# A change to a kernel

A Trainium2 kernel in raw Bass. Each change is traced through the code before it is run; then its result is given, and at the end why.

## The inputs

From the reference program:

~~~python
D_MODEL = 1024
BATCH = 1
SEQ = 1024
DEPTH = 1
DEC_BATCH = 8
DEC_SEQ = 4
PAST_LEN = 1024
PAGE_SIZE = 128
POOL_WIDTH = D_MODEL // 2
POOL_WINDOWS = (2, 4, 8, 16)
POOL_GROUP = POOL_WIDTH // len(POOL_WINDOWS)
POOL_HIST = max(POOL_WINDOWS) - 1
ATTN_WIDTH = D_MODEL - POOL_WIDTH
HEAD_DIM = 64
N_HEADS = ATTN_WIDTH // HEAD_DIM
IDX_HEADS = 4
IDX_DIM = 64
TOPK_MAX = 256
Q_BLOCK = 128
D_FF = 4 * D_MODEL
NORM_EPS = 1e-6
NEG_INF = -1e30
IN_SPLITS = (POOL_WIDTH, ATTN_WIDTH, ATTN_WIDTH, ATTN_WIDTH,
             IDX_HEADS * IDX_DIM, IDX_DIM, IDX_HEADS)
IN_WIDTH = sum(IN_SPLITS)
kernel_name = 'hymba_pool_dsa_hybrid_step'
_drawn_inputs = setup_inputs
def setup_inputs(seed: int = 0) -> dict:
    key = jax.random.key(seed)
    ks = jax.random.split(key, 20)
    n_pages = PAST_LEN // PAGE_SIZE
    n_used = DEC_BATCH * n_pages
    n_pool = (n_used * 5) // 4
    f32 = jnp.float32
    nrm = lambda k, s, sc=1.0: jax.random.normal(k, s, f32) * sc
    page_table = jax.random.permutation(ks[7], n_pool)[:n_used].reshape(DEC_BATCH, n_pages).astype(jnp.int32)
    return {
        'x_prompt': nrm(ks[0], (BATCH, SEQ, D_MODEL)),
        'x_sample': nrm(ks[1], (DEC_BATCH, DEC_SEQ, D_MODEL)),
        'cache_k': nrm(ks[2], (DEPTH, n_pool, PAGE_SIZE, N_HEADS, HEAD_DIM)),
        'cache_v': nrm(ks[3], (DEPTH, n_pool, PAGE_SIZE, N_HEADS, HEAD_DIM)),
        'cache_kidx': nrm(ks[4], (DEPTH, n_pool, PAGE_SIZE, IDX_DIM)),
        'state_pool': nrm(ks[5], (DEPTH, DEC_BATCH, POOL_HIST, POOL_WIDTH)),
        'page_table': page_table,
        'ln1': 1.0 + nrm(ks[8], (DEPTH, D_MODEL), 0.1),
        'w_in': nrm(ks[9], (DEPTH, D_MODEL, IN_WIDTH), D_MODEL ** -0.5),
        'w_pool': nrm(ks[10], (DEPTH, len(POOL_WINDOWS), POOL_GROUP, POOL_GROUP), POOL_GROUP ** -0.5),
        'pool_scale': 1.0 + nrm(ks[11], (DEPTH, POOL_WIDTH), 0.1),
        'w_out': nrm(ks[12], (DEPTH, D_MODEL, D_MODEL), D_MODEL ** -0.5),
        'ln2': 1.0 + nrm(ks[13], (DEPTH, D_MODEL), 0.1),
        'w_ff1': nrm(ks[14], (DEPTH, D_MODEL, D_FF), D_MODEL ** -0.5),
        'w_ff2': nrm(ks[15], (DEPTH, D_FF, D_MODEL), D_FF ** -0.5),
        'ln_f': 1.0 + nrm(ks[16], (D_MODEL,), 0.1),
    }
def setup_inputs(seed=0):
    import zlib
    import numpy as np
    out = dict(_drawn_inputs(seed))
    spreads = {}
    factors = {}
    for name, (base, spread) in spreads.items():
        noise = np.random.default_rng([zlib.crc32(name.encode()), seed]).standard_normal(out[name].shape)
        drawn = base * np.exp(spread * noise) if base else spread * noise
        out[name] = __import__('jax').numpy.asarray(drawn.astype(out[name].dtype))
    for name, factor in factors.items():
        out[name] = (out[name] * factor).astype(out[name].dtype)
    return out
~~~

## The kernel

This version passes the check below. Parts that the changes do not touch are left out, as marked.

~~~python
import concourse.bass as bass
from concourse import mybir
from contextlib import ExitStack
def hymba_pool_dsa_step(nc, x_prompt, x_sample, cache_k, cache_v, cache_kidx, state_pool, page_table,
                        ln1, w_in, w_pool, pool_scale, w_out, ln2, w_ff1, w_ff2, ln_f,
                        y_prompt, y_sample, k_prompt, v_prompt, kidx_prompt, pool_prompt,
                        k_sample, v_sample, kidx_sample, pool_sample):
    F = mybir.dt.float32
    R = mybir.dt.float32r
    I = mybir.dt.int32
    BF = mybir.dt.bfloat16
    U8 = mybir.dt.uint8
    ALU = mybir.AluOpType
    ACT = mybir.ActivationFunctionType
    P = 128
    NP, D = x_prompt.shape[1], x_prompt.shape[2]
    NB, TS = x_sample.shape[0], x_sample.shape[1]
    NS = NB * TS
    T = NP + NS
    KC = D // P
    H, DH = cache_k.shape[3], cache_k.shape[4]
    PAGE = cache_k.shape[2]
    NPG = page_table.shape[1]
    NPOOL = cache_k.shape[1]
    DI = cache_kidx.shape[3]
    AW = H * DH
    PW = state_pool.shape[3]
    HIST = state_pool.shape[2]
    IH = (w_in.shape[2] - PW - 3 * AW - DI) // (DI + 1)
# ... lines 30 to 32 left out
    TOPK = min(256, NP // 4)
    NT = NP // P + 1
    QB = NP // P
    TG = [(0, 384), (384, 384), (768, T - 768)]
    TB = [(0, 4), (4, 8), (8, 9)]
    rows = [P] * (NT - 1) + [NS]
    SK = NPG * PAGE + NS
    G = 2
    BG = NB // G
    PS = 4
    HQ = H * TS
    first_ranked = TOPK // P
# ... lines 45 to 48 left out
    ND = NR - NA
# ... lines 50 to 54 left out
    N_QI, N_KI, N_U, N_V, N_K, N_Q = 0, 2, 3, 3 + C4, 3 + 2 * C4, 3 + 3 * C4
    N_OUT = 3 + 4 * C4
    N_FF = N_OUT + KC
    FG = 4
# ... lines 59 to 72 left out
    kip_o = kidx_prompt[0, 0].rearrange("(t p) d -> p t d", p=P)
    ks_o = k_sample[0].rearrange("b t h d -> (b t) (h d)")
    vs_o = v_sample[0].rearrange("b t h d -> (b t) (h d)")
    kis_o = kidx_sample[0].rearrange("b t d -> (b t) d")
# ... lines 77 to 80 left out
    with ctx:
        base = (nc.sbuf_base + 31) // 32 * 32
        def at(name, off, shape, dt):
            return nc.alloc_sbuf_tensor_at(name, shape, dt, offset=base + off, align_bytes=16)
        A_X = 0
        A_Q = A_X + 2 * KC * T * 4
        A_K = A_Q + C4 * T * 4
        A_V = A_K + C4 * T * 4
        A_M = A_V + NT * AW * 4
        A_T = A_M + (moff[QB] + T) * 4
# ... lines 91 to 105 left out
        qiT = at("qiT", A_Q, [P, 3, T], F)
        qT = at("qT", A_Q, [P, C4, T], F)
        kT = at("kT", A_K, [P, C4, T], F)
        kidx_rows = at("kidx_rows", A_K, [P, NB, NPG, DI], F)
# ... lines 110 to 112 left out
        srel = at("srel", A_V, [P, SK], F)
        zqi = at("zqi", A_V + SK * 4, [P, 2, IH, NB * (NS + TS)], F)
        A_KT = A_V + (SK + 2 * IH * NB * (NS + TS)) * 4
        kidxT = at("kidxT", A_KT, [P, 2, NPG // 2 * PAGE], F)
        qswap = at("qswap", A_KT + NPG * PAGE * 4, [P, IH // 2, NS], F)
        hrow = at("hrow", A_V, [P, NT, D], F)
        score = at("score", A_M, [P, moff[QB] + T], F)
        SO = moff[QB]
        chunk = at("chunk", A_Q, [P, 2, 16 + T], F)
# ... lines 122 to 128 stand in the diff
        A_U = A_R + 2 * NT * P * 4 + (16 + T) * 4
# ... lines 130 to 135 stand in the diff
        assert 3 * (16 + T) * 4 + SK * 2 + P * (QB - 1) * 2 <= C4 * T * 4
        cum = at("cum", A_R + 2 * NT * P * 4, [P, SK], F)
        eq = at("eq", A_U, [P, SK], BF)
        prob = at("prob", A_T, [P, 3, NP], F)
        probT = at("probT", A_T + 3 * NP * 4, [P, 2, NP], F)
        orow = at("orow", A_T + 5 * NP * 4, [P, 2, AW], F)
        PB = BG * AW * 4
        page = [at(f"page{i}", A_T + (KC * T * 4 - PB if i == 0 else PB * (i - 1)), [P, BG, AW], F) for i in range(PS)]
        assert 5 * NP * 4 + 2 * AW * 4 <= KC * T * 4 - PB and (PS - 1) * PB + C4 * NS * 4 <= KC * T * 4 - PB
        sampT = at("sampT", A_T + (PS - 1) * PB, [P, C4, NS], F)
        w_att = at("w_att", A_T, [P, C4, D], F)
        pageT = at("pageT", A_V, [P, 2, BG, C4, PAGE], F)
        assert 2 * PB <= (NT - 1) * AW * 4
        zq = at("zq", A_M, [P, C4, NB, H, TS], F)
# ... lines 150 to 179 left out
        wq = sm("wq", [P, NT, IH])
        ws = sm("ws", [P, 1])
# ... lines 182 to 205 left out
        bank = [ctx.enter_context(nc.psum_tensor(f"bank{b}", [P, 512], F)) for b in range(8)]
        plan, uses = {}, [0] * 8
        def take(name, b):
            plan[name] = (b, uses[b])
            uses[b] += 1
        for i, (a, b_) in enumerate(TB):
            for k in range(KC):
                take(("xT", 1, i, k), k)
        take("hist", 6)
        def plan_proj(n):
            for g in range(3):
                take(("proj", n, g), 3 * (n % 2) + g)
        def plan_rows(n):
            for i in range(3):
                take(("rows", n, i), 6 + i % 2)
# ... lines 221 to 226 stand in the diff
                for j in ranked[pair:pair + 2]:
# ... lines 228 to 239 stand in the diff
            if N_V < n <= N_Q:
                plan_rows(n - 1)
        for c in range(C4):
            for g in range(3):
                take(("pool", c, g), 3 * (c % 2) + g)
        heads = [(j, h) for j in range(QB) for h in range(H)]
        def n_half(j):
            return (P * (j + 1) + 511) // 512
        def plan_qk(i):
            j, h = heads[i]
            for hf in range(n_half(j)):
                take(("qk", i, hf), 2 * (i % 2) + hf)
        def plan_pt(i):
            for hf in range(n_half(heads[i][0])):
# ... lines 254 to 284 left out
        for i, (a, b_) in enumerate(TB):
# ... lines 286 to 291 left out
        for t in range(NT):
            for i in range(2):
                take(("yT", t, i), (2 * t + i) % 6)
        def sem(name):
            return ctx.enter_context(nc.semaphore(name))
        full = [sem(f"bank{b}_full") for b in range(8)]
        free = [sem(f"bank{b}_free") for b in range(8)]
        s_const, s_ident = sem("const_loaded"), sem("ident_made")
        s_x = [sem(f"x_loaded{t}") for t in range(NT)]
        s_sq = sem("squares_summed")
        s_ms = sem("mean_square")
        s_rt = sem("root")
        s_rs = sem("rstd_steps")
        s_xsc = sem("rows_scaled")
        s_hi = sem("norm_high")
# ... lines 307 to 313 stand in the diff
        s_relu = sem("score_relu")
        s_diag = sem("scores_causal")
        s_mask01 = sem("plain_masks")
        s_kl = sem("kidx_loaded")
        s_qsw = sem("queries_swapped")
        s_zqi = sem("zqi_made")
        s_sm = sem("sample_masked")
# ... lines 321 to 346 left out
        s_wqp = sem("head_weights_part")
# ... lines 348 to 357 left out
        def wait_full(eng, name):
            b, u = plan[name]
            eng.wait_ge(full[b], u + 1)
            return bank[b]
        def wait_evac(eng, name):
            b, u = plan[name]
            eng.wait_ge(free[b], u + 1)
        def begin(pe, name):
            b, u = plan[name]
            if u:
                pe.wait_ge(free[b], u)
            return bank[b]
        def fullof(name):
            return full[plan[name][0]]
        def freeof(name):
            return free[plan[name][0]]
        def w_load(sp, n):
            if n >= 2:
                sp.wait_ge(s_wlo, n - 1)
            dst = w_raw[n % 2][:, :].rearrange("p (k n) -> p k n", k=KC)
            if n < N_OUT:
                c0 = in_cols[n]
                w = min(P, w_in.shape[2] - c0)
                sp.dma_start(dst[:, :, 0:w], win[:, :, c0:c0 + w]).then_inc(s_w[n % 2], 16)
            else:
                c0 = P * (n - N_OUT)
                sp.dma_start(dst, wout[:, :, c0:c0 + P]).then_inc(s_w[n % 2], 16)
# ... lines 385 to 391 left out
        def _(sp):
            for t in range(NT):
                src = xp[t] if t < NT - 1 else xs_d
                sp.dma_start(xrow[0:rows[t], t, :], src).then_inc(s_x[t], 16)
# ... lines 396 to 398 left out
            def pages_in(dst, src, b, p, sem_):
                r = sp.value_load(pages[0:1, b * NPG + p:b * NPG + p + 1], min_val=0, max_val=NPOOL - 1)
                sp.dma_start(dst, src[bass.ds(r, 1)].rearrange("o t d -> (o t) d")).then_inc(sem_, 16)
# ... lines 402 to 408 left out
            def unit_load(i):
                src, g, p = (ck, cv)[i // (G * NPG)], i // NPG % G, i % NPG
                if i == 0:
                    sp.wait_ge(s_mask, NR)
                    sp.wait_ge(s_krow[0], 6 * 16)
                    sp.wait_ge(s_krow[1], 4 * 16)
# ... lines 415 to 431 left out
            for t in range(NT):
                src = xp[t] if t < NT - 1 else xs_d
                sp.dma_start(hrow[0:rows[t], t, :], src).then_inc(s_hx[t], 16)
            def up_load(s, i, n0, back):
                n = n0 + i
                sp.wait_ge(s_wlo, n - 1 + 8 * back)
                dst = w_raw[n % 2][:, :].rearrange("p (k n) -> p k n", k=KC)
                sp.dma_start(dst, wf1[s, i]).then_inc(s_w[n % 2], 16)
            def down_load(s, i, n0, back):
                n = n0 + i
                sp.wait_ge(s_wlo, n - 1 + 8 * back)
                dst = w_raw[n % 2][:, :].rearrange("p (k n) -> p k n", k=FG)
                sp.dma_start(dst, wf2[s, i]).then_inc(s_w[n % 2], 16)
# ... lines 445 to 454 left out
            for t in range(NT):
                sp.dma_start(hres[0:rows[t], t, :], h_spill[t, 0:rows[t]]).then_inc(s_yl[t], 16)
            sp.dma_start(lnf_row[:, :], ln_f.rearrange("(a n) -> a n", a=1).broadcast_to([P, D])).then_inc(s_lf, 16)
        @block.gpsimd
        def _(pool):
            def split(n, last_use):
# ... lines 461 to 465 left out
                nc.gpsimd.tensor_tensor(w_lo[n % 2][:, :], w_raw[n % 2][:, :], w_hi[n % 2][:, :].bitcast(F),
                                        ALU.subtract).then_inc(s_wlo, 1)
# ... lines 468 to 491 left out
            for i, j in enumerate(search):
                n = P * (j + 1) if j < QB else SK
                a_, b_ = (n - 2 * TOPK + 1, TOPK - 1) if i < ND else (2 * (n + 1 - 2 * TOPK), 2 * TOPK - n - 1)
                nc.gpsimd.memset(c_a[:, i:i + 1], float(a_)).then_inc(s_cst, 1)
                nc.gpsimd.memset(c_b[:, i:i + 1], float(b_)).then_inc(s_cst, 1)
# ... lines 497 to 503 left out
            nc.gpsimd.memset(w_raw[0][:, :].rearrange("p (k n) -> p k n", k=KC)[:, :, DI + IH:P], 0.0).then_inc(s_kwz, 1)
            pool.wait_ge(s_kwz, 1)
            proj_split(2)
            wait_full(pool, ("xT", 1, 2, KC - 1))
            for j in range(first_ranked):
                nc.gpsimd.memset(score[:, moff[j]:moff[j + 1]], 0.0).then_inc(s_mask01, 1)
            pool.wait_ge(s_mask01, first_ranked)
            for j in range(first_ranked):
                v = score[:, moff[j] + P * j:moff[j + 1]]
# ... lines 513 to 515 left out
            for g in range(3):
                wait_evac(pool, ("proj", 0, g))
                wait_evac(pool, ("proj", 1, g))
            pool.wait_ge(s_qsw, 2 * 16)
            pool.wait_ge(s_zqi, 1)
            zv = zqi[:, :, :, :].rearrange("p v (c u) (b s) -> p v c u b s", u=2, s=NS + TS)
            for u in range(2):
                for half, src in ((u, qiT[:, 0:2, NP:T]), (1 - u, qswap[:, :, :])):
                    r = slice(DI * half, DI * half + DI)
                    nc.gpsimd.tensor_copy(zv[r, half, :, u, :, 0:TS],
                                          src[r].rearrange("p c (b t) -> p c b t", b=NB)).then_inc(s_zqi, 1)
            pool.wait_ge(s_zqi, 5)
            proj_split(3)
            proj_split(4)
            for j in ranked:
                last = [x for x in scored if x[0] == j][-1]
                wait_evac(pool, ("score", j, last[1], last[2]))
                v = score[:, moff[j] + P * j:moff[j + 1]]
                nc.gpsimd.affine_select(out=v, in_=v, compare_op=ALU.is_ge, fill=NEG, base=0,
                                        pattern=[[-1, P]], channel_multiplier=1).then_inc(s_diag, 1)
            wait_evac(pool, ("ssum", 2))
            v = score[0:NS, SO + NPG * PAGE:SO + SK].rearrange("r (b t) -> r b t", b=NB)
            nc.gpsimd.affine_select(out=v, in_=v, compare_op=ALU.is_ge, fill=NEG, base=0,
                                    pattern=[[-TS, NB], [-1, TS]], channel_multiplier=1).then_inc(s_sm, 1)
            pool.wait_ge(s_sm, 1)
            nc.gpsimd.affine_select(out=v, in_=v, compare_op=ALU.is_ge, fill=NEG, base=TS - 1,
# ... lines 542 to 547 stand in the diff
                ins.then_inc(s_pw, 1)
                step[0] += 1
            def pool_part(c, i):
                src, es = chunk[:, c % 2, :], ext[:, c]
                cur, ecur = (src, es) if i == 0 else (pwork[(i - 1) % 2][:, :], ew[:, (i - 1) % 2])
                if i == 0:
                    if c == 0:
# ... lines 555 to 560 stand in the diff
                                              src[:, 16 + NP:16 + T].rearrange("p (b t) -> p b t", b=NB)))
                    pool.wait_ge(s_pw, step[0])
                if i <= c:
                    lag = 1 << i
                    dst, edst = pwork[i % 2][:, :], ew[:, i % 2]
                    did(nc.gpsimd.tensor_tensor(dst[:, 16:16 + NP], cur[:, 16:16 + NP], cur[:, 16 - lag:16 - lag + NP], ALU.add))
                    lo = 2 * lag - 1
                    did(nc.gpsimd.tensor_tensor(edst[:, :, lo:HIST + TS], ecur[:, :, lo:HIST + TS],
                                                ecur[:, :, lo - lag:HIST + TS - lag], ALU.add))
                else:
                    did(nc.gpsimd.tensor_tensor(cur[:, 16:32], cur[:, 16:32], rcnt[:, c, :], ALU.mult))
                    did(nc.gpsimd.tensor_copy(cur[:, 16 + NP:16 + T].rearrange("p (b t) -> p b t", b=NB),
                                              ecur[:, :, HIST:HIST + TS]))
                    pool.wait_ge(s_pw, step[0])
                    nc.gpsimd.tensor_tensor(pooled[:, c, :], cur[:, 16:16 + T], pooled[:, c, :],
                                            ALU.subtract).then_inc(s_pooled, 1)
# ... lines 577 to 587 left out
            for c in range(C4):
                for u in range(2):
                    nc.gpsimd.tensor_copy(zq[DH * u:DH * u + DH, c, :, 2 * c + u, :],
                                          qT[DH * u:DH * u + DH, c, NP:T].rearrange("p (b t) -> p b t", b=NB)).then_inc(s_zq, 1)
# ... lines 592 to 596 left out
            def ff_split(n, last_use):
# ... lines 598 to 601 left out
                nc.gpsimd.tensor_tensor(w_lo[n[0] % 2][:, :], w_raw[n[0] % 2][:, :],
                                        w_hi[n[0] % 2][:, :].bitcast(F), ALU.subtract).then_inc(s_wlo, 1)
# ... lines 604 to 634 left out
        def _(act):
# ... lines 636 to 643 left out
            act.dma_start(hist[:, :], state_pool[0].rearrange("b t c -> (b t) c")).then_inc(s_hl, 16)
            act.wait_ge(s_ident, 4)
            nsq, nhi, nrs = [0], [0], [0]
            def norm(ln, src, gain, hi):
                for i, (a, b_) in enumerate(TB):
                    for t in range(a, b_):
                        if ln == 1:
                            act.wait_ge(s_x[t], 16)
                        elif ln == 2:
                            for i_ in range(2):
                                wait_evac(act, ("hrow" if t < NT - 1 else "smp",) + ((t, i_) if t < NT - 1 else (i_,)))
                            act.dma_start(h_spill[t, 0:rows[t]], src[0:rows[t], t, :]).then_inc(s_hst[t], 16)
# ... lines 656 to 661 left out
                        nc.scalar.activation(junk_, src[0:rows[t], t, :], ACT.Square,
                                             accum_out=ssq[0:rows[t], t:t + 1]).then_inc(s_sq, 1)
                        nsq[0] += 1
                    act.wait_ge(s_ms, nrs[0] + 1)
                    nc.scalar.activation(nrm[:, 1, a:b_], nrm[:, 0, a:b_], ACT.Sqrt).then_inc(s_rt, 1)
# ... lines 667 to 670 left out
                for i, (a, b_) in enumerate(TB):
                    n = sum(rows[a:b_])
                    for k in range(KC):
                        ps = wait_full(act, ("xT", ln, i, k))
                        nc.scalar.activation(hi[:, k, P * a:P * a + n], ps[:, 0:n], ACT.Identity,
                                             scale=gain[:, k:k + 1]).then_inc(s_hi, 1)
            def evac(name, dst, src):
                wait_full(act, name)
                nc.scalar.activation(dst, src, ACT.Copy).then_inc(freeof(name), 1)
            def proj_out(n, dst):
                for g, (t0, w) in enumerate(TG):
                    b = plan[("proj", n, g)][0]
                    evac(("proj", n, g), dst[:, t0:t0 + w], bank[b][:, 0:w])
            def rows_out(n, dst):
                for i, (a, b_) in enumerate(TB):
                    b = plan[("rows", n, i)][0]
                    if i < 2:
                        evac(("rows", n, i), dst[:, a:b_, :], bank[b][:, :].rearrange("p (t n) -> p t n", n=P))
                    else:
                        evac(("rows", n, i), dst[0:NS, NT - 1, :], bank[b][0:NS, 0:P])
            norm(1, xrow, g1, xn_hi)
            evac("hist", ext[:, :, :, 0:HIST],
# ... lines 693 to 724 stand in the diff
                evac(name, score[0:NS, SO + 512 * i:SO + 512 * i + w], bank[plan[name][0]][0:NS, 0:w])
            counted = [0]
            def count():
                it = counted[0]
                if it == ROUNDS:
                    return
                counted[0] += 1
# ... lines 732 to 739 left out
            def proj_count(n, dst):
                for g, (t0, w) in enumerate(TG):
                    b = plan[("proj", n, g)][0]
                    if N_U <= n < N_V:
                        c = n - N_U
                        wait_full(act, ("proj", n, g))
                        nc.scalar.activation(pooled[:, c, t0:t0 + w], bank[b][:, 0:w], ACT.Copy, scale=float(2 << c)).then_inc(s_uw, 1)
# ... lines 747 to 749 left out
            def k_rows(c):
                if c >= 2:
                    act.wait_ge(s_krow[c % 2], (64 if c % 2 == 0 else 32))
                elif c == 0:
                    act.wait_ge(s_krow[0], 32)
                    act.wait_ge(s_wq, 1)
                rows_out(N_K + c, krow[:, c % 2])
                for i in range(3):
                    wait_evac(act, ("rows", N_K + c, i))
                act.dma_start(kp_o[:, :, P * c:P * c + P], krow[:, c % 2, 0:NT - 1, :]).then_inc(s_krow[c % 2], 16)
                act.dma_start(ks_o[:, P * c:P * c + P], krow[0:NS, c % 2, NT - 1, :]).then_inc(s_krow[c % 2], 16)
            for c in range(C4):
                if c >= 2:
                    act.wait_ge(s_pooled, c - 1)
                    act.wait_ge(s_ut, c - 1)
                proj_count(N_U + c, chunk[:, c % 2, 16:16 + T])
            for c in range(C4):
                if c >= 2:
# ... lines 768 to 773 stand in the diff
                    act.dma_start(pool_prompt[0, 0], utail[n0:n0 + HIST, :]).then_inc(s_pst, 16)
                    for b in range(NB):
                        r = UT - NS + TS * b
                        act.dma_start(pool_sample[0, b, HIST - TS:HIST, :], utail[r:r + TS, :]).then_inc(s_pst, 16)
                    act.dma_start(pool_sample[0, :, 0:HIST - TS, :], state_pool[0, :, TS:HIST, :]).then_inc(s_pst, 16)
                else:
                    rows_out(N_V + c - 1, vrow[:, :, P * (c - 1):P * c])
            for c in range(C4):
                proj_count(N_K + c, kT[:, c, :])
                if c == 0:
                    rows_out(N_V + C4 - 1, vrow[:, :, P * (C4 - 1):P * C4])
                    for i in range(3):
                        wait_evac(act, ("rows", N_V + C4 - 1, i))
# ... lines 787 to 805 left out
            def pT_out(i):
# ... lines 807 to 813 left out
                hf = name[2]
                w = min(512, P * (j + 1) - 512 * hf)
                evac(name, probT[:, i % 2, 512 * hf:512 * hf + w], bank[plan[name][0]][:, 0:w])
            def o_high(j):
                ps = wait_full(act, ("oT", j))
                nc.scalar.activation(cc_hi[:, C4:KC, P * j:P * j + P], ps[:, :].rearrange("p (c n) -> p c n", n=P),
                                     ACT.Copy).then_inc(s_ohi, 1)
# ... lines 821 to 854 left out
            def soT_out(g):
                name = ("soT", g)
                ps = wait_full(act, name)
                for c in range(C4):
                    for u in range(2):
                        src = ps[:, :].rearrange("p (c j h q) -> p c j h q", c=C4, j=BG, h=H)
                        dst = sampT[DH * u:DH * u + DH, c, BG * TS * g:BG * TS * (g + 1)]
                        nc.scalar.activation(dst.rearrange("p (j q) -> p j q", j=BG),
                                             src[DH * u:DH * u + DH, c, :, 2 * c + u, :], ACT.Copy).then_inc(
# ... lines 864 to 874 left out
            def ff_high(slot, q0, base_, r):
                tiles = [(i, g) for i in range(FG) for g in range(3)]
                for q in range(len(tiles) + 1):
                    if q < len(tiles):
# ... lines 879 to 883 left out
                        nc.scalar.activation(relu[:, q % 3, 0:w], bank[b][:, 0:w], ACT.Relu).then_inc(s_fr, 1)
                    if q >= 1:
                        i, g = tiles[q - 1]
                        b, (t0, w) = 3 * (i % 2) + g, TG[g]
                        act.wait_ge(free[b], ff_base[b] + base_ + i // 2 + 1 + FPS * r)
                        nc.scalar.activation(hid_hi[slot][:, i, t0:t0 + w], relu[:, (q - 1) % 3, 0:w],
                                             ACT.Copy).then_inc(s_fh, 1)
# ... lines 891 to 901 left out
            for t in range(NT):
                act.wait_ge(s_y, t + 1)
                dst = yp_o[t] if t < NT - 1 else ys_o
                act.dma_start(dst, hres[0:rows[t], t, :]).then_inc(s_yo, 16)
            act.wait_ge(s_yo, 16 * NT)
            act.wait_ge(s_store, 2 * 16)
            act.wait_ge(s_pst, (NB + 2) * 16)
            act.wait_ge(s_krow[0], 6 * 16)
            act.wait_ge(s_krow[1], 4 * 16)
        @block.vector
        def _(dve):
            nsq, nrs, nms = [0], [0], [0]
            def norm(ln, src):
                for i, (a, b_) in enumerate(TB):
                    dve.wait_ge(s_sq, nsq[0] + b_)
                    c = slice(a, b_)
                    nc.vector.tensor_scalar(nrm[:, 0, c], ssq[:, c], 1.0 / D, EPS, ALU.mult, ALU.add).then_inc(s_ms, 1)
# ... lines 919 to 930 left out
                    for t in range(a, b_):
# ... lines 932 to 934 left out
                        if ln == 3:
                            if t == 0:
                                dve.wait_ge(s_lf, 16)
                            nc.vector.scalar_tensor_tensor(v, v, nrm[0:rows[t], 4, t:t + 1], lnf_row[0:rows[t], :],
                                                           ALU.mult, ALU.mult).then_inc(s_y, 1)
                        else:
                            nc.vector.tensor_scalar(v, v, nrm[0:rows[t], 4, t:t + 1], None, ALU.mult).then_inc(s_xsc, 1)
                nsq[0] += NT
            def norm_low(ln, gain, hi, lo):
                for i, (a, b_) in enumerate(TB):
                    n = sum(rows[a:b_])
                    for k in range(KC):
                        name = ("xT", ln, i, k)
                        dve.wait_ge(s_hi, (ln - 1) * len(TB) * KC + i * KC + k + 1)
                        nc.vector.scalar_tensor_tensor(lo[:, k, P * a:P * a + n], bank[k][:, 0:n], gain[:, k:k + 1],
                                                       hi[:, k, P * a:P * a + n].bitcast(F), ALU.mult,
                                                       ALU.subtract).then_inc(freeof(name), 1)
            norm(1, xrow)
            dve.wait_ge(s_iota, 1)
            for c in range(C4):
                nc.vector.tensor_scalar(rcnt[:, c, :], count16[:, :], float(2 << c), 1.0 / (2 << c),
                                        ALU.min, ALU.mult).then_inc(s_rc, 1)
            norm_low(1, g1, xn_hi, xn_lo)
            dve.wait_ge(s_rc, C4)
            for c in range(C4):
                nc.vector.reciprocal(rcnt[:, c, :], rcnt[:, c, :]).then_inc(s_rc, 1)
# ... lines 961 to 973 stand in the diff
                dst = score[:, moff[j] + c:moff[j] + c + w]
                if h == 0:
                    ps = wait_full(dve, name)
                    nc.vector.tensor_scalar(dst, ps[:, 0:w], 0.0, wq[:, j, 0:1], ALU.max, ALU.mult).then_inc(freeof(name), 1)
                else:
                    relus += 1
                    dve.wait_ge(s_relu, relus)
# ... lines 981 to 995 stand in the diff
            steps = [0]
            def step(ins):
                ins.then_inc(s_bs, 1)
                steps[0] += 1
            def after(n):
                if steps[0] > n:
                    dve.wait_ge(s_bs, steps[0] - n)
            for i, j in enumerate(search):
# ... lines 1004 to 1015 left out
            for i in range(NR - 1, -1, -1):
                v, r, n = rows_of(search[i])
                step(nc.vector.tensor_scalar(v, v, sgn[0:r, i:i + 1], None, ALU.mult))
                if i == ND:
                    after(0)
                    nc.vector.tensor_scalar(lack[:, :], sgn[:, :], 0.0, None, ALU.mult).then_inc(s_cand, 1)
# ... lines 1022 to 1024 left out
            def search_round(it, last):
# ... lines 1026 to 1039 left out
                nc.vector.scalar_tensor_tensor(delta[:, :], lack[:, :], 0.0 if last else 0.5, bit_f[:, :],
                                               ALU.add, ALU.mult).then_inc(s_bs, 1)
                done(ND + 2)
                nc.vector.tensor_scalar(bit_f[:, :], bit_f[:, :], 0.5, None, ALU.mult).then_inc(s_bs, 1)
# ... lines 1044 to 1075 left out
            dve.wait_ge(s_pst, (NB + 2) * 16)
            def mask(j, part):
# ... lines 1078 to 1094 left out
                if part == 4:
                    nc.vector.tensor_scalar(v, cum[0:r, 0:n], -NEG, NEG, ALU.mult, ALU.add).then_inc(s_mask, 1)
            for part in range(5):
                mask(ranked[0], part)
            for c in range(C4):
                for g, (t0, w) in enumerate(TG):
                    name = ("pool", c, g)
                    dve.wait_ge(s_phi, 3 * c + g + 1)
                    nc.vector.scalar_tensor_tensor(cc_lo[:, c, t0:t0 + w], bank[plan[name][0]][:, 0:w], pscale[:, c:c + 1],
                                                   cc_hi[:, c, t0:t0 + w].bitcast(F), ALU.mult,
                                                   ALU.subtract).then_inc(freeof(name), 1)
            dve.wait_ge(s_mask01, 2 * first_ranked)
            dve.wait_ge(s_krow[0], 6 * 16)
            dve.wait_ge(s_krow[1], 4 * 16)
# ... lines 1109 to 1112 left out
            def logits(i):
# ... lines 1114 to 1123 left out
                for hf in range(n_half(j)):
                    wait_evac(dve, ("qk", i, hf))
                if n_half(j) == 2:
                    nc.vector.tensor_scalar(nmx[:, i % 4:i % 4 + 1], mx[:, i % 4, 0:1], mx[:, i % 4, 1:2], -DH ** -0.5,
                                            ALU.max, ALU.mult).then_inc(s_nm, 1)
                else:
                    nc.vector.tensor_scalar(nmx[:, i % 4:i % 4 + 1], mx[:, i % 4, 0:1], -DH ** -0.5, None,
                                            ALU.mult).then_inc(s_nm, 1)
# ... lines 1132 to 1173 left out
            def s_logits(g):
# ... lines 1175 to 1182 left out
                nc.vector.tensor_scalar(nmx[:, g:g + 1], mx[:, 2 + g, 0:1], -DH ** -0.5, None, ALU.mult).then_inc(s_nm, 1)
            dve.wait_ge(s_store, 2 * 16)
            for g in range(G):
                for p in range(NPG):
                    i = g * NPG + p
                    for j in range(1, BG, 2):
                        name = ("kT", g, p, j)
                        ps = wait_full(dve, name)
                        nc.vector.tensor_copy(pageT[:, i % 2, j], ps[:, :].rearrange("p (c n) -> p c n", n=PAGE)).then_inc(freeof(name), 1)
# ... lines 1192 to 1202 left out
            for g in range(G):
# ... lines 1204 to 1206 left out
                nc.vector.tensor_scalar(sorow[:, :], ps[:, :], rden[:, g, 0:1], None, ALU.mult).then_inc(freeof(("so", g)), 1)
            for t in range(NT):
                dve.wait_ge(s_hx[t], 16)
                for i in range(2):
# ... lines 1211 to 1213 left out
                    nc.vector.tensor_tensor(v, ps[0:rows[t], :], v, ALU.add).then_inc(freeof(name), 1)
                    if t == NT - 1:
                        wait_evac(dve, name)
                        ps = wait_full(dve, ("smp", i))
                        nc.vector.tensor_tensor(v, ps[0:rows[t], :], v, ALU.add).then_inc(freeof(("smp", i)), 1)
            norm(2, hrow)
            norm_low(2, g2, hn_hi, hn_lo)
            def ff_low(slot, q0, base_, r):
                tiles = [(i, g) for i in range(FG) for g in range(3)]
                for q in range(len(tiles) + 1):
                    if q < len(tiles):
# ... lines 1225 to 1227 left out
                        nc.vector.scalar_tensor_tensor(relu[:, q % 3, 0:w], bank[b][:, 0:w], 0.0, relu[:, q % 3, 0:w],
                                                       ALU.max, ALU.mult).then_inc(free[b], 1)
                    if q >= 1:
                        i, g = tiles[q - 1]
                        t0, w = TG[g]
                        dve.wait_ge(s_fh, q0 + q + 3 * FG * r)
                        nc.vector.tensor_tensor(hid_lo[slot][:, i, t0:t0 + w], relu[:, (q - 1) % 3, 0:w],
                                                hid_hi[slot][:, i, t0:t0 + w].bitcast(F), ALU.subtract).then_inc(s_fl, 1)
            def ff_sum(base_, r):
                for m in range(KC):
                    for g, (t0, w) in enumerate(TG):
# ... lines 1239 to 1241 left out
                        nc.vector.tensor_tensor(v, bank[b][:, 0:w], v, ALU.add).then_inc(free[b], 1)
# ... lines 1243 to 1252 left out
            for t in range(NT):
                dve.wait_ge(s_yl[t], 16)
                for i in range(2):
# ... lines 1256 to 1258 left out
                    nc.vector.tensor_tensor(v, ps[0:rows[t], :], v, ALU.add).then_inc(freeof(name), 1)
            norm(3, hres)
        @block.tensor
        def _(pe):
            pe.wait_ge(s_ident, 6 + IH)
            def mm(out, lhsT, rhs, start, stop):
                return nc.tensor.matmul(out, lhsT, rhs, start=start, stop=stop)
            def norm_T(ln, src):
                for i, (a, b_) in enumerate(TB):
                    pe.wait_ge(s_xsc, (ln - 1) * NT + b_)
# ... lines 1269 to 1278 left out
            def proj(n, hi, lo, ln):
# ... lines 1280 to 1282 left out
                for g, (t0, w) in enumerate(TG):
                    if n == 0:
                        wait_evac(pe, ("xT", 1, g, KC - 1))
# ... lines 1286 to 1289 left out
                    last.then_inc(fullof(("proj", n, g)), 1)
            def to_rows(n, src):
                for g in range(3):
                    wait_evac(pe, ("proj", n, g))
                for i, (a, b_) in enumerate(TB):
                    ps = begin(pe, ("rows", n, i))
                    for t in range(a, b_):
                        last = nc.tensor.transpose(ps[0:rows[t], P * (t - a):P * (t - a) + P],
                                                   src[:, P * t:P * t + rows[t]], ident[:, :])
                    last.then_inc(fullof(("rows", n, i)), 1)
            norm_T(1, xrow)
            pe.wait_ge(s_hl, 16)
            ps = begin(pe, "hist")
            for c in range(C4):
                last = nc.tensor.transpose(ps[:, NB * HIST * c:NB * HIST * (c + 1)], hist[:, P * c:P * c + P],
                                           ident[0:NB * HIST, 0:NB * HIST])
            last.then_inc(full[6], 1)
# ... lines 1307 to 1320 stand in the diff
                    last = nc.tensor.transpose(ps[:, PAGE * q:PAGE * q + PAGE],
                                               kidx_rows[:, b, 2 * q:2 * q + 2, :].rearrange("p u d -> p (u d)"),
                                               ident[:, :])
                last.then_inc(fullof(("kidxT", b)), 1)
            pe.wait_ge(s_kl, 16 * NB * NPG)
            pe.wait_ge(s_zqi, 5)
            kidx_T(0)
            for b in range(NB):
                if b + 1 < NB:
                    kidx_T(b + 1)
                wait_evac(pe, ("kidxT", b))
# ... lines 1332 to 1343 stand in the diff
                w = 512 if i < 2 else NS
                ps = begin(pe, ("ssum", i))
                mm(ps[0:NS, 0:w], hsum[:, :], srel[:, 512 * i:512 * i + w], True, True).then_inc(fullof(("ssum", i)), 1)
            def u_rows(c):
                for g in range(3):
                    wait_evac(pe, ("proj", N_U + c, g))
                ps = begin(pe, "utail") if c == 0 else bank[plan["utail"][0]]
                last = nc.tensor.transpose(ps[0:UT, P * c:P * c + P], chunk[:, c % 2, 16 + T - UT:16 + T], ident[:, :])
                last.then_inc(s_ut if c < C4 - 1 else fullof("utail"), 1)
            for n in range(3, N_OUT):
                proj(n, xn_hi, xn_lo, 1)
# ... lines 1355 to 1360 left out
            for c in range(C4):
                pe.wait_ge(s_pooled, c + 1)
                for g, (t0, w) in enumerate(TG):
                    name = ("pool", c, g)
                    ps = begin(pe, name)
                    mm(ps[:, 0:w], wpool[:, c, :], pooled[:, c, t0:t0 + w], True, True).then_inc(fullof(name), 1)
            def qk(i):
                j, h = heads[i]
                r0 = DH * (h % 2)
                for hf in range(n_half(j)):
                    w = min(512, P * (j + 1) - 512 * hf)
                    ps = begin(pe, ("qk", i, hf))
                    mm(ps[:, 0:w], qT[r0:r0 + DH, h // 2, P * j:P * j + P],
                       kT[r0:r0 + DH, h // 2, 512 * hf:512 * hf + w], True, True).then_inc(fullof(("qk", i, hf)), 1)
            def p_T(i):
                j, h = heads[i]
                pe.wait_ge(s_exp, i + 1)
                for hf in range(n_half(j)):
# ... lines 1379 to 1382 left out
                    last.then_inc(fullof(("pT", i, hf)), 1)
            def pv(i):
                j, h = heads[i]
                ps = begin(pe, ("o", j)) if h == 0 else bank[plan[("o", j)][0]]
                for hf in range(n_half(j)):
                    wait_evac(pe, ("pT", i, hf))
# ... lines 1389 to 1391 left out
                if h == H - 1:
                    last.then_inc(fullof(("o", j)), 1)
            def o_T(j):
# ... lines 1395 to 1398 left out
                last.then_inc(fullof(("oT", j)), 1)
            for c in range(C4):
                for g in range(3):
                    wait_evac(pe, ("proj", N_Q + c, g))
            for i in range(3):
                wait_evac(pe, ("rows", N_V + C4 - 1, i))
# ... lines 1405 to 1419 left out
            def page_T(i):
                g, p = i // NPG, i % NPG
                pe.wait_ge(s_pg[i % PS], 16 * BG * (i // PS + 1))
                for j in range(BG):
# ... lines 1424 to 1426 left out
                    last.then_inc(fullof(("kT", g, p, j)), 1)
# ... lines 1428 to 1458 left out
            def sp_T(g):
                pe.wait_ge(s_exp, len(heads) + g + 1)
                for i in range(3):
# ... lines 1462 to 1466 left out
                    last.then_inc(fullof(("spT", g, i)), 1)
# ... lines 1468 to 1584 left out
def kernel(**inputs):
# ... lines 1586 to 1598 left out
    hist, pw = inputs['state_pool'].shape[2:]
# ... lines 1600 to 1607 left out
~~~

## The check

Each version is built for the chip and then run in the instruction-level simulator with its race detector on. The run must end, and the outputs must be finite and agree with the reference within bounds. A version can fail by a data race, a semaphore race, a deadlock, NaN or inf, wrong values, a read of memory that it has not written, or a refusal by the build. The simulator fills memory that was never written with NaN and refuses most reads of bytes that still belong to an earlier tile.

## Change 1, to the kernel above

~~~diff
--- before.py
+++ after.py
@@ -122,7 +122,14 @@
         pwork = [at("pwork0", A_Q + 2 * (16 + T) * 4, [P, 16 + T], F)]
         pooled = at("pooled", A_T, [P, C4, T], F)
         hist = at("hist", A_T, [NB * HIST, PW], F)
-        kid2 = at("kid2", A_T + 3 * T * 4, [P, T], F)
+        RT = P * first_ranked
+        qst = at("qst", A_T, [P, 2, IH, NP - RT], R)
+        kst = at("kst", A_T + 2 * IH * (NP - RT) * 4, [P, NP], R)
+        qst_f = at("qst_f", A_T, [P, 2, IH, NP - RT], F)
+        kst_f = at("kst_f", A_T + 2 * IH * (NP - RT) * 4, [P, NP], F)
+        kirow = at("kirow", A_T + (2 * IH * (NP - RT) + NP) * 4, [P, NT, DI + IH], F)
+        klow = at("klow", A_Q + 3 * T * 4, [P, NP], R)
+        klow_f = at("klow_f", A_Q + 3 * T * 4, [P, NP], F)
         A_R = A_T + C4 * T * 4
         krow = at("krow", A_R, [P, 2, NT, P], F)
         pwork.append(at("pwork1", A_R + 2 * NT * P * 4, [P, 16 + T], F))
@@ -130,6 +137,7 @@
         UT = 16 + NS
         utail = at("utail", A_U, [UT, PW], F)
         ew = at("ew", A_U + PW * 4, [P, 2, NB, HIST + TS], F)
+        assert A_T + (2 * IH * (NP - RT) + NP + NT * (DI + IH)) * 4 <= A_U + PW * 4
         assert A_U + PW * 4 + 2 * NB * (HIST + TS) * 4 <= A_T + KC * T * 4
         sjunk = [at("sjunk0", A_Q + 3 * (16 + T) * 4, [P, SK], BF),
                  at("sjunk1", A_Q + 3 * (16 + T) * 4 + SK * 2, [P, P * (QB - 1)], BF)]
@@ -221,6 +229,10 @@
         for n in range(3):
             plan_proj(n)
         plan_rows(N_KI)
+        for b in range(NB):
+            take(("kidxT", b), 3 + b % 4)
+        for i in range(3):
+            take(("ssc", i), i)
         scored = []
         for pair in range(0, len(ranked), 2):
             for h in range(IH):
@@ -228,12 +240,8 @@
                     for hf, c in enumerate(range(0, P * (j + 1), 512)):
                         take(("score", j, h, hf), len(scored) % 6)
                         scored.append((j, h, hf, c, min(512, P * (j + 1) - c)))
-        for b in range(NB):
-            take(("kidxT", b), 3 + b % 4)
         for i in range(3):
-            take(("ssc", i), i)
-        for i in range(3):
-            take(("ssum", i), 3 + i)
+            take(("ssum", i), 6 + i % 2)
         take("utail", 7)
         for n in range(3, N_OUT):
             plan_proj(n)
@@ -307,7 +315,8 @@
         s_w = [sem(f"weights_loaded{s}") for s in range(2)]
         s_whi, s_wlo = sem("weights_high"), sem("weights_low")
         s_kwz = sem("kiwi_padding")
-        s_kid, s_kid_dma = sem("kidx_copied"), sem("kidx_doubled")
+        s_qhi, s_qlo, s_qst = sem("queries_high"), sem("queries_low"), sem("queries_doubled")
+        s_kid, s_klo, s_kid_dma = sem("kidx_high"), sem("kidx_low"), sem("kidx_stacked")
         s_krow = [sem(f"krow_stored{s}") for s in range(2)]
         s_store = sem("stored")
         s_wq, s_ws = sem("head_weights"), sem("sample_weights")
@@ -542,6 +551,7 @@
                                     pattern=[[TS, NB], [0, TS]], channel_multiplier=-1).then_inc(s_sm, 1)
             nc.gpsimd.memset(chunk[:, :, 0:16], 0.0).then_inc(s_pad, 1)
             nc.gpsimd.memset(pwork[0][:, 0:16], 0.0).then_inc(s_pad, 1)
+            pool.wait_ge(s_relu, (IH - 1) * len(scored) // IH)
             nc.gpsimd.memset(pwork[1][:, 0:16], 0.0).then_inc(s_pad, 1)
             step = [0]
             def did(ins):
@@ -555,6 +565,7 @@
                         wait_evac(pool, "hist")
                         pool.wait_ge(s_rc, 2 * C4)
                         pool.wait_ge(s_pad, 3)
+                        pool.wait_ge(s_krow[0], 2 * 16)
                     for g in range(3):
                         wait_evac(pool, ("proj", N_U + c, g))
                     did(nc.gpsimd.tensor_copy(ext[:, c, :, HIST:HIST + TS],
@@ -693,32 +704,50 @@
                  bank[6][:, 0:C4 * NB * HIST].rearrange("p (c b t) -> p c b t", c=C4, b=NB))
             proj_out(0, qiT[:, 0, :])
             proj_out(1, qiT[:, 1, :])
+            for g in range(3):
+                wait_evac(act, ("proj", 0, g))
+                wait_evac(act, ("proj", 1, g))
+            wait_full(act, "hist")
+            qh = qst[:, 0].rearrange("p (c u) n -> p c u n", u=2)
+            for u in range(2):
+                r = slice(DI * u, DI * u + DI)
+                nc.scalar.activation(qh[r, :, u, :], qiT[r, 0:2, RT:NP], ACT.Copy).then_inc(s_qhi, 1)
+            wait_full(act, ("xT", 1, 2, KC - 1))
+            act.dma_start(qswap[DI:2 * DI, :, :], qiT[0:DI, 0:2, NP:T]).then_inc(s_qsw, 16)
+            act.dma_start(qswap[0:DI, :, :], qiT[DI:2 * DI, 0:2, NP:T]).then_inc(s_qsw, 16)
             proj_out(2, qiT[:, 2, :])
             for g in range(3):
                 wait_evac(act, ("proj", 2, g))
-            nc.scalar.activation(kid2[0:DI, :], qiT[0:DI, 2, :], ACT.Copy).then_inc(s_kid, 1)
-            act.dma_start(kid2[DI:2 * DI, :], qiT[0:DI, 2, :]).then_inc(s_kid_dma, 16)
-            for g in range(3):
-                wait_evac(act, ("proj", 0, g))
-                wait_evac(act, ("proj", 1, g))
-            wait_full(act, ("xT", 1, 2, KC - 1))
-            act.dma_start(qswap[DI:2 * DI, :, :], qiT[0:DI, 0:2, NP:T]).then_inc(s_qsw, 16)
-            act.dma_start(qswap[0:DI, :, :], qiT[DI:2 * DI, 0:2, NP:T]).then_inc(s_qsw, 16)
-            rows_out(N_KI, krow[:, 0])
+            nc.scalar.activation(kst[0:DI, :], qiT[0:DI, 2, 0:NP], ACT.Copy).then_inc(s_kid, 1)
+            act.wait_ge(s_qlo, 2)
+            act.wait_ge(s_qhi, 2)
+            for k in range(2):
+                part = qst_f[:, k].rearrange("p (c u) n -> p c u n", u=2)
+                for u in range(2):
+                    r, o = slice(DI * u, DI * u + DI), slice(DI * (1 - u), DI * (1 - u) + DI)
+                    act.dma_start(part[o, :, u, :], part[r, :, u, :]).then_inc(s_qst, 16)
+            for i, (a, b_) in enumerate(TB):
+                name = ("rows", N_KI, i)
+                if i < 2:
+                    evac(name, kirow[:, a:b_, :], bank[plan[name][0]][:, :].rearrange("p (t n) -> p t n", n=P)[:, :, 0:DI + IH])
+                else:
+                    evac(name, kirow[0:NS, NT - 1, :], bank[plan[name][0]][0:NS, 0:DI + IH])
+            act.wait_ge(s_klo, 1)
+            act.dma_start(kst_f[DI:2 * DI, :], klow_f[0:DI, :]).then_inc(s_kid_dma, 16)
             for i in range(3):
                 wait_evac(act, ("rows", N_KI, i))
-            act.dma_start(kip_o, krow[:, 0, 0:NT - 1, 0:DI]).then_inc(s_krow[0], 16)
-            act.dma_start(kis_o, krow[0:NS, 0, NT - 1, 0:DI]).then_inc(s_krow[0], 16)
+            act.dma_start(kip_o, kirow[:, 0:NT - 1, 0:DI]).then_inc(s_krow[0], 16)
+            act.dma_start(kis_o, kirow[0:NS, NT - 1, 0:DI]).then_inc(s_krow[0], 16)
             act.wait_ge(s_wq, 1)
             for h in range(IH):
                 act.dma_start(ws[NS * h:NS * h + NS, :], wq[0:NS, NT - 1, h:h + 1]).then_inc(s_ws, 16)
+            for b in range(NB):
+                name = ("kidxT", b)
+                evac(name, kidxT[:, b % 2, :], bank[plan[name][0]][:, :])
             for j, h, hf, c, w in scored:
                 if h > 0:
                     ps = wait_full(act, ("score", j, h, hf))
                     nc.scalar.activation(ps[:, 0:w], ps[:, 0:w], ACT.Relu).then_inc(s_relu, 1)
-            for b in range(NB):
-                name = ("kidxT", b)
-                evac(name, kidxT[:, b % 2, :], bank[plan[name][0]][:, :])
             for i in range(3):
                 w = 512 if i < 2 else NS
                 name = ("ssum", i)
@@ -768,6 +797,7 @@
                     wait_full(act, ("rows", N_V + c - 2, 2))
                 proj_count(N_V + c, vchunk[:, c % 2, :])
                 if c == 0:
+                    act.wait_ge(s_krow[0], 2 * 16)
                     evac("utail", utail[:, :], bank[7][0:UT, :])
                     wait_evac(act, "utail")
                     n0 = UT - NS - HIST
@@ -961,13 +991,31 @@
             dve.wait_ge(s_const, 5 * 16)
             for c in range(C4):
                 nc.vector.tensor_scalar(pscale[:, c:c + 1], pscale[:, c:c + 1], 1.0 / (2 << c), None, ALU.mult).then_inc(s_psc, 1)
+            ql = qst[:, 1].rearrange("p (c u) n -> p c u n", u=2)
+            qh = qst[:, 0].rearrange("p (c u) n -> p c u n", u=2)
+            for u in range(2):
+                r = slice(DI * u, DI * u + DI)
+                dve.wait_ge(s_qhi, u + 1)
+                nc.vector.tensor_tensor(ql[r, :, u, :], qiT[r, 0:2, RT:NP], qh[r, :, u, :].bitcast(F),
+                                        ALU.subtract).then_inc(s_qlo, 1)
+            dve.wait_ge(s_kid, 1)
+            nc.vector.tensor_tensor(klow[0:DI, :], qiT[0:DI, 2, 0:NP], kst[0:DI, :].bitcast(F), ALU.subtract).then_inc(s_klo, 1)
             for i in range(3):
                 wait_evac(dve, ("rows", N_KI, i))
             nc.vector.memset(wq[:, NT - 1, :], 0.0).then_inc(s_wqp, 1)
-            nc.vector.tensor_copy(wq[:, 0:NT - 1, :], krow[:, 0, 0:NT - 1, DI:DI + IH]).then_inc(s_wqp, 1)
+            nc.vector.tensor_copy(wq[:, 0:NT - 1, :], kirow[:, 0:NT - 1, DI:DI + IH]).then_inc(s_wqp, 1)
             dve.wait_ge(s_wqp, 2)
-            nc.vector.tensor_copy(wq[0:NS, NT - 1, :], krow[0:NS, 0, NT - 1, DI:DI + IH]).then_inc(s_wq, 1)
+            nc.vector.tensor_copy(wq[0:NS, NT - 1, :], kirow[0:NS, NT - 1, DI:DI + IH]).then_inc(s_wq, 1)
             dve.wait_ge(s_wq, 1)
+            dve.wait_ge(s_ws, IH * 16)
+            for i in range(3):
+                ps = wait_full(dve, ("ssc", i))
+                if i < 2:
+                    dst = srel[:, 0:NPG * PAGE].rearrange("p (q u t) -> p u q t", u=2, t=PAGE)[:, i]
+                    src = ps[:, :].rearrange("p (q t) -> p q t", t=PAGE)
+                else:
+                    dst, src = srel[:, NPG * PAGE:SK], ps[:, 0:NS]
+                nc.vector.tensor_scalar(dst, src, 0.0, ws[:, 0:1], ALU.max, ALU.mult).then_inc(free[i], 1)
             relus = 0
             for j, h, hf, c, w in scored:
                 name = ("score", j, h, hf)
@@ -981,15 +1029,6 @@
                     wait_evac(dve, ("score", j, h - 1, hf))
                     nc.vector.scalar_tensor_tensor(dst, bank[plan[name][0]][:, 0:w], wq[:, j, h:h + 1], dst,
                                                    ALU.mult, ALU.add).then_inc(freeof(name), 1)
-            dve.wait_ge(s_ws, IH * 16)
-            for i in range(3):
-                ps = wait_full(dve, ("ssc", i))
-                if i < 2:
-                    dst = srel[:, 0:NPG * PAGE].rearrange("p (q u t) -> p u q t", u=2, t=PAGE)[:, i]
-                    src = ps[:, :].rearrange("p (q t) -> p q t", t=PAGE)
-                else:
-                    dst, src = srel[:, NPG * PAGE:SK], ps[:, 0:NS]
-                nc.vector.tensor_scalar(dst, src, 0.0, ws[:, 0:1], ALU.max, ALU.mult).then_inc(free[i], 1)
             dve.wait_ge(s_diag, len(ranked))
             dve.wait_ge(s_sm, 2)
             dve.wait_ge(s_cst, 2 * NR + 3)
@@ -1307,14 +1346,6 @@
             for n in range(3):
                 proj(n, xn_hi, xn_lo, 1)
             to_rows(N_KI, qiT[:, 2, :])
-            pe.wait_ge(s_kid, 1)
-            pe.wait_ge(s_kid_dma, 16)
-            for j, h, hf, c, w in scored:
-                name = ("score", j, h, hf)
-                ps = begin(pe, name)
-                r0 = DI * (h % 2)
-                mm(ps[:, 0:w], qiT[r0:r0 + DI, h // 2, P * j:P * j + P], kid2[r0:r0 + DI, c:c + w], True,
-                   True).then_inc(fullof(name), 1)
             def kidx_T(b):
                 ps = begin(pe, ("kidxT", b))
                 for q in range(NPG // 2):
@@ -1332,12 +1363,21 @@
                 for i in range(3):
                     if b == 0:
                         begin(pe, ("ssc", i))
-                    rhs = kidxT[:, b % 2, :] if i < 2 else kid2[:, NP:T]
+                    rhs = kidxT[:, b % 2, :] if i < 2 else qiT[:, 2, NP:T]
                     w = 512 if i < 2 else NS
                     for h in range(IH):
                         last = mm(bank[i][NS * h:NS * h + NS, 0:w], zqi[:, i % 2, h, NS * b:NS * b + NS], rhs, b == 0, b == NB - 1)
                     if b == NB - 1:
                         last.then_inc(full[i], 1)
+            pe.wait_ge(s_kid, 1)
+            pe.wait_ge(s_kid_dma, 16)
+            pe.wait_ge(s_qst, 4 * 16)
+            for j, h, hf, c, w in scored:
+                name = ("score", j, h, hf)
+                ps = begin(pe, name)
+                t0 = P * j - RT
+                mm(ps[:, 0:w], qst[:, 0, h, t0:t0 + P], kst[:, c:c + w], True, False)
+                mm(ps[:, 0:w], qst[:, 1, h, t0:t0 + P], kst[:, c:c + w], False, True).then_inc(fullof(name), 1)
             for i in range(3):
                 wait_evac(pe, ("ssc", i))
             for i in range(3):
~~~

### Trace

1. The diff, hunk by hunk.
- Layout: `kid2` goes. `qst`, `kst` (R, with F aliases) and `kirow` enter A_T, and `klow` enters A_Q.
- A space assert is added.
- Bank plan: `kidxT` and `ssc` are taken before the scores; `ssum` moves to banks 6, 7, 6.
- Semaphores: `s_qhi`, `s_qlo`, `s_qst` and `s_klo` are new; `s_kid` and `s_kid_dma` get new names.
- Pool: one wait on `s_relu` before the `pwork[1]` memset, and one on `s_krow[0]` before the chunk work.
- Act: query highs, early `qswap` DMAs, key high, four `qst` DMAs, rows into `kirow`, the `klow` DMA; `kidxT` evacuations precede the relus.
- Act: `utail` waits on `s_krow[0]`.
- DVE: query and key lows, `wq` from `kirow`, `ssc` before the scores.
- PE: scores go after `ssc`, with two matmuls each; the third `ssc` rhs is `qiT[:, 2, NP:T]`.

2. Sizes: T=1056, NP=1024, RT=256, IH=4, DI=64, NT=9. Bytes from A_T: `qst` 0 to 24576, `kst` to 28672, `kirow` (9·68·4=2448) to 31120. A_U is 16896+9216+4288=30400, and A_U+2048 is 32448, so the new assert holds by 1328 bytes. `klow` runs from A_Q+12672 to 16768. That starts where `qiT` ends and stops before A_K at 16896. No total grows.

3. Do earlier users of A_T collide? `hist` (0 to 2048) lies under `qst`. Act executes `wait_full(act, "hist")` before the first `qh` write, and that increment is on the last `hist` transpose. Matmul-class instructions complete in order, so its reads are over. The places of `xrow` and the square junk are left out. However, the `qh` writes follow the evacuations of proj 0 and 1, hence all xT transposes and squares.

4. Later users of A_T: `pooled` (0 to 16896) and `krow` (16896 to 26112) overlie `qst` and `kst`. Act writes them only after a projection n≥3 is full, which PE issues after all scores. `pwork[1]` padding, 26112 to 26176, lies in `kst`. Pool has already passed `wait_evac(pool, ("ssum", 2))`, behind every score matmul. The added wait is (3·40)//4=30. `scored` has 10 pieces times 4 heads, 30 of them with h>0, so 30 is reached exactly.

5. `kirow` (28672 to 31120) lies under the body of `pwork[1]` and the start of `utail`. Its DMA readers are the two stores, 32 in all. Pool has `pool.wait_ge(s_krow[0], 2 * 16)` before its first chunk step, and Act waits the same before `evac("utail"...)`. Could a later store meet that 32? `k_rows(0)` waits 32 before issuing, so no. `cum` also overlaps, but the mask parts follow `s_pst`, whose DMAs Act issues after the krow wait. The DVE reads for `wq` precede the scores.

6. A_Q: `pwork[0]` (8576 to 12864) overlaps `klow` from 12672, and `sjunk` overlaps it too. The only reader by DMA is covered by `s_kid_dma`, which PE awaits before the scores; both users come after score evacuations. Chunk padding lands in `qiT[:, 0, 0:16]` and `qiT[:, 1, 16:32]`, and `pwork[0]` padding in `qiT[:, 2, 32:48]`. Their readers precede the scores on each queue.

7. Bank sequence. Bank 0: xT three times, proj 0, proj 2, `ssc` 0 at use 5, then scores. Banks 3 to 5: xT three times, proj 1, `kidxT` b and b+4, then scores. Bank 6: xT three times, hist, rows 0, rows 2, `kidxT` 3 and 7, `ssum` 0 and 2. Bank 7: xT, rows 1, `ssum` 1, `utail`. PE issues in exactly this order, and `begin` waits for the preceding free. Each use gets one free: kidxT by Act, `ssc` and score by DVE. Relu increments only `s_relu`. No count is off.

8. Is there a cycle? Act: `qhi`, qswap DMAs, proj 2, kid, waits qlo, qst DMAs, rows, waits klo, stores, waits wq, ws DMAs, kidxT, relus. DVE: lows after qhi and kid, waits rows, wq, waits ws, `ssc`, scores. PE: kidxT and ssc need `s_zqi` 5, which Pool supplies after proj 0 and 1 and qsw. Those need neither scores nor kidxT. Act reaches the kidxT evacuations without PE's ssc. DVE's ssc wait is met before any score is needed. Pool's `proj_split(3)` and `proj_split(4)` reuse slots whose last projections, 1 and 2, are past. The SP lines that load `kidx_rows` are left out; no printed line ties them to scores.

9. `kidxT` slots: evacuation b=2 overwrites slot 0. PE issues the b=2 transposes after the b=0 matmuls, so full of b=2 implies those finished. Evacuation 7 follows the b=5 matmuls likewise.

10. `qiT[:, 2, NP:T]` replaces the doubled keys. Do its rows 64 to 127 spoil the sum? They hold four head-weight rows and zeros from the padded weights, all written. The zqi variant is `i % 2` = 0. `zv[r, half...]` fills only rows 0 to 63 of variant 0, for u=0 from `qiT` and u=1 from `qswap`. The rest is memset zero. Finite times zero adds nothing, and PE already awaited proj 2's evacuation.

11. Score algebra. For h=2c+u, the high sits in half u of `qst[:, 0, h]`; the DMA copies it to half 1-u, and k=1 does so for the low. `kst` has key high on top and low below. The first matmul gives qh·kh+qh·kl, the second ql·kh+ql·kl, accumulated by start True then False, with full on the second. For j=2, t0=0; j=5, t0=384; j=7, t0=640, ending at 768. Widths are 128 to 512. All heads and columns are covered.

12. Are the DMAs ordered? `act.wait_ge(s_qlo, 2)` and `s_qhi` precede them; source and target halves are disjoint, and DVE reads only source halves. PE awaits 64 on `s_qst`, 16 on `s_kid_dma`, and `s_kid`. The qswap DMAs follow waits on both evacuations and xT. The `s_qsw` total stays 32.

13. Legality: the F aliases make the DMAs F to F, since an R destination on the Act queue would be a cast, which the Trainium skill's DMA page allows only on GpSimd. Does a matmul reading `kst[64:128]`, written under `kst_f`, upset a rounding check of the builder? The bits are those of R-written data, copied whole. The Trainium skill does not say how such a check goes by name; this stays a residual risk. DVE subtractions have both SBUF inputs starting in one quadrant, with outputs in SBUF.

14. `kirow` evacuation: source [128,4,68], target [128,4,68]; last piece [32,68]. `wq` reads tiles 0 to 7 and rows 0 to 31 of tile 8, all written. `srel` is written earlier than before, after xT and proj, and `zqi` beside it starts 4224 bytes on.

15. Precision: at most the rounding of the low parts is lost. A near tie at rank 256 could flip, but the change is of fp32 size.

16. Weighing: no fault is met. The riskiest new access is the score matmul over `kst` and `qst`, filled from two engines and five DMAs, closed by `pe.wait_ge(s_qst, 4 * 16)` with the waits on `s_kid` and `s_kid_dma`. Next come the `kirow` overlaps, closed by the `s_krow[0]` waits. The alias naming and top-k rounding keep some doubt. The forecast is a pass.

Verdict before the run: it passes the check (chance of passing: 80 in 100).

### Result

The version read memory that it had not written, or went out of bounds.

~~~text
RuntimeError: Attempt to read data for sbuf tensor qst_f_78 (id: 35) accessed memory that's potentially conflicting with
  - qst_76 (line 84, 
~~~

## Trying a fix

The message says that a read through `qst_f_78`, id 35, met bytes that conflict with `qst_76`, allocated at line 84, the return in `at`; the rest is cut. Act and DVE write `qst` by name. Then `part = qst_f[:, k]` makes the Activation-queue DMAs read those bytes as another tensor that never wrote them. The added `qst_f = at(...)` set this off. Step 13 took the alias for a mere change of dtype, but the simulator keeps bytes by tensor. The same slip waits twice: `klow_f` reads what `klow` wrote, and the matmuls read through `kst` what a DMA wrote through `kst_f`. The repair must keep one tensor per region and, on the Activation queue, still give the DMA F on both sides. `bitcast(F)` on the access patterns does this, as the DVE subtractions already do; R destinations would need a cast.

~~~diff
--- before.py
+++ after.py
@@ -126,9 +126,6 @@
         qst = at("qst", A_T, [P, 2, IH, NP - RT], R)
         kst = at("kst", A_T + 2 * IH * (NP - RT) * 4, [P, NP], R)
-        qst_f = at("qst_f", A_T, [P, 2, IH, NP - RT], F)
-        kst_f = at("kst_f", A_T + 2 * IH * (NP - RT) * 4, [P, NP], F)
         kirow = at("kirow", A_T + (2 * IH * (NP - RT) + NP) * 4, [P, NT, DI + IH], F)
         klow = at("klow", A_Q + 3 * T * 4, [P, NP], R)
-        klow_f = at("klow_f", A_Q + 3 * T * 4, [P, NP], F)
         A_R = A_T + C4 * T * 4
         krow = at("krow", A_R, [P, 2, NT, P], F)
@@ -723,8 +720,8 @@
             act.wait_ge(s_qhi, 2)
             for k in range(2):
-                part = qst_f[:, k].rearrange("p (c u) n -> p c u n", u=2)
+                part = qst[:, k].rearrange("p (c u) n -> p c u n", u=2)
                 for u in range(2):
                     r, o = slice(DI * u, DI * u + DI), slice(DI * (1 - u), DI * (1 - u) + DI)
-                    act.dma_start(part[o, :, u, :], part[r, :, u, :]).then_inc(s_qst, 16)
+                    act.dma_start(part[o, :, u, :].bitcast(F), part[r, :, u, :].bitcast(F)).then_inc(s_qst, 16)
             for i, (a, b_) in enumerate(TB):
                 name = ("rows", N_KI, i)
@@ -734,5 +731,5 @@
                     evac(name, kirow[0:NS, NT - 1, :], bank[plan[name][0]][0:NS, 0:DI + IH])
             act.wait_ge(s_klo, 1)
-            act.dma_start(kst_f[DI:2 * DI, :], klow_f[0:DI, :]).then_inc(s_kid_dma, 16)
+            act.dma_start(kst[DI:2 * DI, :].bitcast(F), klow[0:DI, :].bitcast(F)).then_inc(s_kid_dma, 16)
             for i in range(3):
                 wait_evac(act, ("rows", N_KI, i))
~~~

Every read of `qst`, `kst` and `klow` now goes through the tensor that wrote the bytes, at the same addresses and with the same semaphores, so no count or space total moves. The new risk is the build: the DMAs write as F what the score matmuls read as R, now under one name, and a check for rounded producers could object. The bits are copies of rounded values. A later fault over reused bytes could also have been hidden. A pass is somewhat more likely than not. Chance of passing: 62 in 100.

The patched version passed the check.

The run bears out the cause: with one tensor per region the read is accepted. No objection to the F-written, R-read halves appeared either. The `kst` and `klow` edits were not tested alone, so their share is unproven. The try counted two further places of the slip, but there was a third: the score matmuls read through `qst` the halves that the DMAs wrote through `qst_f`. The patch only quiets the check: addresses, bytes, queue and waits stay the same, and nothing of the change is given up. The patched version was not run on a chip.

## Why change 1 failed

The deciding rule comes from the stated check, which "refuses most reads of bytes that still belong to an earlier tile", and from the message; equal addresses and a completed wait do not change which name owns the bytes. Before the change, `kid2` was a single F tensor: Act wrote its first half, a DMA from `qiT` wrote its second, and the matmuls read both under that one name, so the rule was kept.

On a chip the names do not exist: same addresses, same 4-byte values, ordered by `s_qlo`, `s_qhi` and the PE waits. Only the checker objects, and the repair satisfies it rather than curing a hardware fault.

The trace in hindsight. Step 13 went wrong. It held the aliases legal as F-to-F DMAs and noted that `kst[64:128]` is "written under `kst_f`", but asked only about a rounding check and left it as "a residual risk"; the patched version, which still writes those bytes as F and reads them as R, passed. Step 12 checked the order of the copies but not the name behind `part[r, :, u, :]`.

The printed code showed enough: that source comes from `qst_f`, nothing writes it under that name before the first of the four copies, and the writers name `qst[:, 0]` and `qst[:, 1]`. The passing kernel views R data as F with `.bitcast(F)` on the same tensor, as in `w_hi[n % 2][:, :].bitcast(F)`.

Step 2 holds on a recount: A_U is 16896+9216+4288=30400, the assert margin is 32448−31120=1328, `qiT` ends at 12672 and `klow` at 16768. Step 16's "no fault is met" is false for the same reason as step 13, and it named the alias only after the riskier accesses, as a remaining doubt.

To carry over. When a change allocates a second tensor over live bytes, for another dtype or any other reason, check for each read that the bytes were last written under that very tensor name; for most reads, order and equal addresses do not satisfy this checker.
